# A second product order for the first output-projection pair, with the weight-block schedule, evacuation algebra and activation-block slots rearranged to match

A Trainium2 kernel in Tile, reviewed for correctness before it was run.

## The reference

~~~python
import jax, jax.numpy as jnp
from jax import lax
import numpy as np
D_MODEL = 2048
BATCH = 1
SEQ = 512
DEPTH = 1
CHUNK = 64
N_PREV = 8
N_BAND = N_PREV + 1
MEM_LEN = 256
HEAD_DIM = 128
W_A = 512
CONV_WIDTH = 3
H_B = 8
W_B = H_B * HEAD_DIM
H_M = 4
W_M = H_M * HEAD_DIM
N_BRANCH = 3
MAX_REL = 256
EPS = 1e-6
SPLIT_SIZES = (W_A, W_A, W_A, W_A,
               W_B, W_B, W_B, W_B,
               W_M, W_M,
               D_MODEL, D_MODEL, D_MODEL)
N_IN = sum(SPLIT_SIZES)
kernel_name = "hybrid_gated_conv_chunkattn_memory"
def rms_norm(x, g):
    xf = x.astype(jnp.float32)
    y = xf * lax.rsqrt(jnp.mean(xf * xf, axis=-1, keepdims=True) + EPS)
    return (y * g.astype(jnp.float32)).astype(x.dtype)
def short_conv_mixer(b, c, xin, conv_w):
    u = c * xin
    s = u.shape[1]
    up = jnp.pad(u, ((0, 0), (CONV_WIDTH - 1, 0), (0, 0)))
    y = up[:, 0:s] * conv_w[0]
    for tap in range(1, CONV_WIDTH):
        y = y + up[:, tap:tap + s] * conv_w[tap]
    return b * y
def relative_bias(rel_table):
    j = jnp.arange(N_BAND, dtype=jnp.int32)[:, None, None]
    iq = jnp.arange(CHUNK, dtype=jnp.int32)[None, :, None]
    ik = jnp.arange(CHUNK, dtype=jnp.int32)[None, None, :]
    rel = (N_PREV - j) * CHUNK + iq - ik
    idx = jnp.clip(rel, -MAX_REL, MAX_REL) + MAX_REL
    bias = rel_table[idx]
    return jnp.transpose(bias, (3, 1, 0, 2))[:, None]
def chunk_band_attention(q, k, v, q_g, k_g, rel_table):
    bsz, s, h, dh = q.shape
    nc = s // CHUNK
    q = rms_norm(q, q_g) * (dh ** -0.5)
    k = rms_norm(k, k_g)
    qc = q.reshape(bsz, nc, CHUNK, h, dh)
    pad = ((0, 0), (N_PREV, 0), (0, 0), (0, 0), (0, 0))
    kp = jnp.pad(k.reshape(bsz, nc, CHUNK, h, dh), pad)
    vp = jnp.pad(v.reshape(bsz, nc, CHUNK, h, dh), pad)
    scores = jnp.stack([jnp.einsum('bnqhd,bnkhd->bhnqk', qc, kp[:, j:j + nc])
                        for j in range(N_BAND)], axis=4).astype(jnp.float32)
    scores = scores + relative_bias(rel_table).astype(jnp.float32)
    valid = (jnp.arange(nc)[:, None] - N_PREV + jnp.arange(N_BAND)[None, :]) >= 0
    scores = jnp.where(valid.reshape(1, 1, nc, 1, N_BAND, 1), scores, -1e30)
    p = jax.nn.softmax(scores.reshape(bsz, h, nc, CHUNK, N_BAND * CHUNK), axis=-1)
    p = p.reshape(bsz, h, nc, CHUNK, N_BAND, CHUNK).astype(v.dtype)
    out = jnp.einsum('bhnqk,bnkhd->bnqhd', p[:, :, :, :, 0], vp[:, 0:nc])
    for j in range(1, N_BAND):
        out = out + jnp.einsum('bhnqk,bnkhd->bnqhd', p[:, :, :, :, j], vp[:, j:j + nc])
    return out.reshape(bsz, s, h * dh)
def memory_attention(q, mk, mv, q_g, k_g):
    bsz, s, h, dh = q.shape
    q = rms_norm(q, q_g) * (dh ** -0.5)
    mk = rms_norm(mk, k_g)
    sc = jnp.einsum('bshd,bmhd->bhsm', q, mk).astype(jnp.float32)
    p = jax.nn.softmax(sc, axis=-1).astype(mv.dtype)
    return jnp.einsum('bhsm,bmhd->bshd', p, mv).reshape(bsz, s, h * dh)
def setup_inputs(seed: int = 0) -> dict:
    key = jax.random.key(seed)
    ks = jax.random.split(key, 20)
    f32 = jnp.float32
    nrm = lambda k, shape, scale: jax.random.normal(k, shape, f32) * scale
    return {
        "x": nrm(ks[0], (BATCH, SEQ, D_MODEL), 1.0),
        "mem": nrm(ks[1], (BATCH, MEM_LEN, D_MODEL), 1.0),
        "norm_g": 1.0 + nrm(ks[2], (DEPTH, D_MODEL), 0.02),
        "w_in": nrm(ks[3], (DEPTH, D_MODEL, N_IN), D_MODEL ** -0.5),
        "b_gate": nrm(ks[4], (DEPTH, N_BRANCH, D_MODEL), 0.02),
        "conv_w": nrm(ks[5], (DEPTH, CONV_WIDTH, W_A), CONV_WIDTH ** -0.5),
        "q_norm_g": 1.0 + nrm(ks[6], (DEPTH, HEAD_DIM), 0.02),
        "k_norm_g": 1.0 + nrm(ks[7], (DEPTH, HEAD_DIM), 0.02),
        "rel_table": nrm(ks[8], (DEPTH, 2 * MAX_REL + 1, H_B), 0.5),
        "mem_norm_g": 1.0 + nrm(ks[9], (DEPTH, D_MODEL), 0.02),
        "w_mem_kv": nrm(ks[10], (DEPTH, D_MODEL, 2 * W_M), D_MODEL ** -0.5),
        "mq_norm_g": 1.0 + nrm(ks[11], (DEPTH, HEAD_DIM), 0.02),
        "mk_norm_g": 1.0 + nrm(ks[12], (DEPTH, HEAD_DIM), 0.02),
        "w_branch_a": nrm(ks[13], (DEPTH, W_A, D_MODEL), W_A ** -0.5),
        "w_branch_b": nrm(ks[14], (DEPTH, W_B, D_MODEL), W_B ** -0.5),
        "w_branch_m": nrm(ks[15], (DEPTH, W_M, D_MODEL), W_M ** -0.5),
        "w_out": nrm(ks[16], (DEPTH, D_MODEL, D_MODEL), (2.0 * DEPTH * D_MODEL) ** -0.5),
    }
def reference(x, mem, norm_g, w_in, b_gate, conv_w, q_norm_g, k_norm_g, rel_table,
              mem_norm_g, w_mem_kv, mq_norm_g, mk_norm_g, w_branch_a, w_branch_b,
              w_branch_m, w_out):
    bsz, s, _ = x.shape
    offsets = np.cumsum(SPLIT_SIZES)[:-1].tolist()
    for l in range(DEPTH):
        h = rms_norm(x, norm_g[l])
        proj = h @ w_in[l]
        (a_b, a_c, a_x, a_z, q, k, v, b_z, mq, m_z,
         g_a, g_b, g_m) = jnp.split(proj, offsets, axis=-1)
        ya = short_conv_mixer(a_b, a_c, a_x, conv_w[l]) * jax.nn.silu(a_z)
        ya = ya @ w_branch_a[l]
        yb = chunk_band_attention(q.reshape(bsz, s, H_B, HEAD_DIM),
                                  k.reshape(bsz, s, H_B, HEAD_DIM),
                                  v.reshape(bsz, s, H_B, HEAD_DIM),
                                  q_norm_g[l], k_norm_g[l], rel_table[l])
        yb = (yb * jax.nn.silu(b_z)) @ w_branch_b[l]
        mkv = rms_norm(mem, mem_norm_g[l]) @ w_mem_kv[l]
        mk, mv = jnp.split(mkv, 2, axis=-1)
        ym = memory_attention(mq.reshape(bsz, s, H_M, HEAD_DIM),
                              mk.reshape(bsz, MEM_LEN, H_M, HEAD_DIM),
                              mv.reshape(bsz, MEM_LEN, H_M, HEAD_DIM),
                              mq_norm_g[l], mk_norm_g[l])
        ym = (ym * jax.nn.silu(m_z)) @ w_branch_m[l]
        merged = (jax.nn.sigmoid(g_a + b_gate[l, 0]) * ya
                  + jax.nn.sigmoid(g_b + b_gate[l, 1]) * yb
                  + jax.nn.sigmoid(g_m + b_gate[l, 2]) * ym)
        x = x + merged @ w_out[l]
    return x
_drawn_inputs = setup_inputs
def setup_inputs(seed=0):
    import zlib
    import numpy as np
    out = dict(_drawn_inputs(seed))
    spreads = {}
    factors = {'norm_g': 5.846,
     'b_gate': 8.0,
     'q_norm_g': 64.0,
     'k_norm_g': 64.0,
     'rel_table': 35.968,
     'mem_norm_g': 64.0,
     'mq_norm_g': 64.0,
     'mk_norm_g': 64.0}
    for name, (base, spread) in spreads.items():
        noise = np.random.default_rng([zlib.crc32(name.encode()), seed]).standard_normal(out[name].shape)
        drawn = base * np.exp(spread * noise) if base else spread * noise
        out[name] = __import__('jax').numpy.asarray(drawn.astype(out[name].dtype))
    for name, factor in factors.items():
        out[name] = (out[name] * factor).astype(out[name].dtype)
    return out
~~~

## The kernel before

This version passed the check below.

~~~python
import heapq
from contextlib import ExitStack
import numpy as np
import concourse.bass as bass
import concourse.tile as tile
from concourse import mybir
from concourse.masks import make_identity
from concourse._compat import with_exitstack
F32 = mybir.dt.float32
F32R = mybir.dt.float32r
AF = mybir.ActivationFunctionType
ALU = mybir.AluOpType
AX = mybir.AxisListType
PSUM = bass.MemoryType.PSUM
P = 128
D = 2048
S = 512
MEM = 256
NK = D // P
NT = S // P
NMT = MEM // P
DH = 128
HB = 8
HM = 4
KB = 2
EPS = 1e-6
NEG = -1.0e30
ZLEN = 639
A_B, A_C, A_X, A_Z = 0, 512, 1024, 1536
C_Q, C_K, C_V, C_BZ = 2048, 3072, 4096, 5120
C_MQ, C_MZ = 6144, 6656
G_A, G_B, G_M = 7168, 9216, 11264
class Engine:
    def __init__(self, tc, engine):
        self.tc, self.engine, self.last = tc, engine, None
    def __getattr__(self, op):
        def call(*args, **kwargs):
            ins = getattr(self.engine, op)(*args, **kwargs)
            if self.last is not None:
                dep = mybir.DependencyInfo(mybir.DependencyClass.NoSync, mybir.DependencyReason.DATA)
                self.tc.add_manual_dep(ins.ins, self.last, dep, reason="in order")
            self.last = ins.ins.name
            return ins
        return call
class Step:
    def __init__(self, mm, split=None):
        self.mm, self.split = mm, split
        self.loads, self.adds, self.post = [], [], []
@with_exitstack
def trunk_layer(ctx: ExitStack, tc, x, mem, gx, gm, w_in, w_kv, bg, cw, hg, relz, w_a, w_b, w_m, w_o, out):
    nc = tc.nc
    PE, ACT, DVE = Engine(tc, nc.tensor), Engine(tc, nc.scalar), Engine(tc, nc.vector)
    POOL, SP = Engine(tc, nc.gpsimd), Engine(tc, nc.sync)
    cst = ctx.enter_context(tc.tile_pool(name="cst", bufs=1))
    big = ctx.enter_context(tc.tile_pool(name="big", bufs=1))
    ring = ctx.enter_context(tc.tile_pool(name="ring", bufs=12))
    wst = ctx.enter_context(tc.tile_pool(name="wst", bufs=3))
    cel = ctx.enter_context(tc.tile_pool(name="cel", bufs=12))
    two = ctx.enter_context(tc.tile_pool(name="two", bufs=2))
    sml = ctx.enter_context(tc.tile_pool(name="sml", bufs=3))
    psp = ctx.enter_context(tc.tile_pool(name="psp", bufs=8, space=PSUM))
    dram = ctx.enter_context(tc.tile_pool(name="dram", bufs=1, space=bass.MemoryType.DRAM))
    ident = cst.tile([P, P], F32, name="ident")
    make_identity(nc, ident)
    mhalf = cst.tile([P, 8], F32, name="mhalf")
    DVE.memset(mhalf, -0.5)
    gm_sb = cst.tile([P, NK], F32, name="gm_sb")
    gx_sb = cst.tile([P, NK], F32, name="gx_sb")
    cw_sb = cst.tile([P, 3, 4], F32, name="cw_sb")
    hg_sb = cst.tile([P, 4], F32, name="hg_sb")
    qg = cst.tile([P, 4], F32, name="qg")
    junk = cst.tile([P, S], F32, name="junk")
    rm = [cst.tile([P, 1], F32, name=f"rm{t}") for t in range(NMT)]
    def slot(i, name, shape=(P, 4, S), dtype=F32):
        return big.tile(list(shape), dtype, tag=f"s{i}", name=name)
    def cell(name, shape=(P, S)):
        return cel.tile(list(shape), F32, tag="c", name=name)
    def raw_tile(name, shape=(P, KB, S)):
        return ring.tile(list(shape), F32, tag="raw", name=name)
    def bank(name, shape=(P, S)):
        return psp.tile(list(shape), F32, tag="ps", name=name)
    steps, later, todo, at = [], [], [], {}
    clock, seq, budget = [0], [0], [0.0]
    LOAD, SPLIT, TASK = 6, 2, 1.35
    def after(n, fn):
        seq[0] += 1
        heapq.heappush(later, (clock[0] + n, seq[0], fn))
    def at_step(i, fn):
        at.setdefault(i, []).append(fn)
    def task(cost, fn):
        todo.append((cost, fn))
    def run_steps():
        for i in range(-LOAD, len(steps)):
            clock[0] = i
            if i + LOAD < len(steps):
                for fn in steps[i + LOAD].loads:
                    fn()
            if i >= 0:
                for fn in steps[i].adds:
                    fn()
            if 0 <= i + SPLIT < len(steps) and steps[i + SPLIT].split:
                steps[i + SPLIT].split()
            if i >= 0:
                steps[i].mm()
                for fn in steps[i].post:
                    fn()
            for fn in at.pop(i, []):
                fn()
            while later and later[0][0] <= i:
                heapq.heappop(later)[2]()
            budget[0] = min(budget[0] + TASK, TASK)
            while todo and budget[0] > 0:
                cost, fn = todo.pop(0)
                budget[0] -= cost
                fn()
        flush()
    def flush():
        while later or todo:
            if later:
                clock[0] = max(clock[0], later[0][0])
                heapq.heappop(later)[2]()
            else:
                todo.pop(0)[1]()
    def rstd_of(ss, n, scale, name, r=None):
        v = sml.tile([P, n], F32, tag="rv", name=f"v_{name}")
        DVE.tensor_scalar(v, ss, scale, EPS, ALU.mult, ALU.add)
        if r is None:
            r = sml.tile([P, n], F32, tag="rr", name=f"r_{name}")
        POOL.tensor_tensor(r, v, mhalf[:, :n], op=ALU.pow)
        t = sml.tile([P, n], F32, tag="rt", name=f"t_{name}")
        DVE.tensor_mul(t, r, r)
        DVE.tensor_mul(t, t, v)
        DVE.tensor_scalar(t, t, -0.5, 1.5, ALU.mult, ALU.add)
        DVE.tensor_mul(r, r, t)
        return r
    def squares(xt, name):
        ss4 = sml.tile([P, 4], F32, tag="ss4", name=f"ss4_{name}")
        for j in range(4):
            ACT.activation(junk, xt[:, j, :], AF.Square, accum_out=ss4[:, j:j + 1])
        return ss4
    def row_rstd(ss4, name, r=None):
        ss = sml.tile([P, 1], F32, tag="ss", name=f"ss_{name}")
        DVE.tensor_reduce(ss, ss4, axis=AX.X, op=ALU.add)
        return rstd_of(ss, 1, 1.0 / D, name, r)
    def split(hi, lo, f):
        ACT.copy(hi, f)
        DVE.tensor_tensor(lo, f, hi.bitcast(F32), op=ALU.subtract)
    def split_w(raw, name):
        hi = wst.tile([P, KB, S], F32R, tag="whi", name=f"whi_{name}")
        lo = wst.tile([P, KB, S], F32R, tag="wlo", name=f"wlo_{name}")
        split(hi, lo, raw)
        return hi, lo
    def load(src, name):
        raw = raw_tile(f"raw_{name}")
        SP.dma_start(raw, src.rearrange("(k p) n -> p k n", p=P))
        return raw
    def products(banks, w, acts, first, last, cont=False):
        whi, wlo = w
        for kk in range(KB):
            for t, ps in enumerate(banks):
                hi, lo = acts(kk, t)
                for i, (l, r) in enumerate(((hi, whi), (hi, wlo), (lo, whi))):
                    PE.matmul(ps, l, r[:, kk, :], start=first and kk == 0 and i == 0,
                              stop=last and kk == KB - 1 and i == 2, skip_group_check=cont)
    def slab(name, src, nk, act, nt, done):
        state = {}
        n = nk // KB
        for c in range(n):
            def do_load(c=c):
                state["raw", c] = load(src[c * KB * P:(c + 1) * KB * P, :], f"{name}_{c}")
            def do_split(c=c):
                state["w", c] = split_w(state["raw", c], f"{name}_{c}")
            def mm(c=c):
                if c == 0:
                    state["ps"] = [bank(f"ps_{name}_{t}") for t in range(nt)]
                products(state["ps"], state["w", c], lambda kk, t: act(c * KB + kk, t), c == 0, c == n - 1)
            st = Step(mm, do_split)
            st.loads.append(do_load)
            if c == n - 1:
                st.post.append(lambda: [done(t, state["ps"][t]) for t in range(nt)])
            steps.append(st)
    ORDER = ("P1", "P5", "P6", "P3", "P7", "P2", "P4")
    LEFT = {"P1": "A11", "P5": "S1", "P6": "S2", "P3": "S4", "P7": "S3", "P2": "A12", "P4": "A22"}
    def pair(name, left, w, done, bias=None):
        n = NK // 2 // KB
        s0 = len(steps)
        raw, ps, cs, st8 = {}, {}, {}, {}
        def loader(b, kh, nh, c):
            def fn():
                raw[b, c] = load(w(kh, nh, c), f"{name}_{b}{c}")
            return fn
        def sub(dst, a, b, c):
            return lambda: DVE.tensor_tensor(raw[dst, c], raw[a, c], raw[b, c], op=ALU.subtract)
        source = {"P1": "11", "P5": "11", "P6": "11", "P3": "22", "P7": "12", "P2": "21", "P4": "21"}
        key = {"P1": "X", "P5": "Z", "P6": "Y", "P3": "Z", "P7": "Y", "P2": "V", "P4": "Y"}
        def bias_of(i):
            return st8["bias"][:, i, :]
        def evac(p):
            b = ps[key[p]]
            new = lambda what: [cell(f"{what}_{name}{t}") for t in range(2)]
            if p == "P1":
                if bias is None:
                    cs["a"] = cs["b"] = new("pa")
                    for t in range(2):
                        ACT.copy(cs["a"][t], b[t])
                else:
                    cs["a"], cs["b"] = new("pa"), new("pb")
                    for t in range(2):
                        DVE.tensor_tensor(cs["a"][t], b[t], bias_of(0), op=ALU.add)
                        DVE.tensor_tensor(cs["b"][t], b[t], bias_of(1), op=ALU.add)
            if p == "P5":
                cs["f"] = new("pf")
                for t in range(2):
                    DVE.tensor_tensor(cs["f"][t], b[t], cs["b"][t], op=ALU.add)
            if p == "P6":
                cs["e"] = new("pe") if bias is None else cs["b"]
                for t in range(2):
                    DVE.tensor_tensor(cs["e"][t], b[t], cs["b"][t], op=ALU.add)
            if p == "P3":
                for t in range(2):
                    DVE.tensor_tensor(cs["e"][t], b[t], cs["e"][t], op=ALU.add)
                done(1, 0, cs["e"])
            if p == "P7":
                for t in range(2):
                    DVE.tensor_tensor(cs["f"][t], b[t], cs["f"][t], op=ALU.add)
                done(1, 2, cs["f"])
            if p == "P2":
                cs["g"] = new("pg")
                for t in range(2):
                    DVE.tensor_tensor(cs["g"][t], b[t], cs["a"][t], op=ALU.add)
                done(0, 0, cs["g"])
            if p == "P4":
                for t in range(2):
                    DVE.tensor_tensor(cs["a"][t], b[t], cs["a"][t], op=ALU.add)
                done(0, 2, cs["a"])
        for p in ORDER:
            for c in range(n):
                def do_split(p=p, c=c):
                    st8["w", p, c] = split_w(raw[source[p], c], f"{name}_{p}_{c}")
                def mm(p=p, c=c):
                    k = key[p]
                    if k not in ps:
                        ps[k] = [bank(f"ps{k}_{name}_{t}") for t in range(2)]
                    hi, lo = left(LEFT[p])
                    opens = p in ("P1", "P5", "P6", "P2")
                    def acts(kk, t):
                        kt, ts = c * KB + kk, slice(t * P, (t + 1) * P)
                        return hi[:, kt, ts], lo[:, kt, ts]
                    products(ps[k], st8["w", p, c], acts, opens and c == 0, c == n - 1, not opens)
                st = Step(mm, do_split)
                if c == n - 1:
                    st.post.append(lambda p=p: evac(p))
                steps.append(st)
        for c in range(n):
            steps[s0 + c].loads.append(loader("11", 0, 0, c))
            steps[s0 + 1 + c].loads.append(loader("12", 0, 1, c))
            steps[s0 + 7 + c].loads.append(loader("22", 1, 1, c))
            steps[s0 + 19 + c].loads.append(loader("21", 1, 0, c))
            steps[s0 + c].adds.append(sub("11", "12", "11", c))
            steps[s0 + 5 + c].adds.append(sub("11", "22", "11", c))
            steps[s0 + (10, 12, 14, 16)[c]].adds.append(sub("12", "22", "12", c))
            steps[s0 + (20, 21, 22, 24)[c]].adds.append(sub("21", "21", "11", c))
        if bias is not None:
            def load_bias():
                st8["bias"] = bias()
            steps[s0].loads.append(load_bias)
    S_OF = {"A11": (0, 1), "A12": (10, 11), "S3": (2, 3), "S1": (6, 8), "S4": (7, 12), "S2": (4, 5), "A22": (9, 13)}
    def piece(dst, src, t, j):
        SP.dma_start(dst[:, j, :], src[t * P:(t + 1) * P, j * S:(j + 1) * S])
    SP.dma_start(gm_sb, gm)
    mraw = [slot(2 + t, f"mem{t}") for t in range(NMT)]
    xraw = [slot((13, 9, 8, 6)[t], f"x{t}") for t in range(NT)]
    mT = []
    def first_loads(j):
        for t in range(NMT):
            piece(mraw[t], mem, t, j)
    first_loads(0)
    def mem_piece(t, k4):
        if not mT:
            for i in range(2):
                mT.append(slot(4 + i, f"mT{i}", (P, 8, MEM)))
        pt = bank(f"pt_mem{t}_{k4}", (P, 4, P))
        for j in range(4):
            PE.transpose(pt[:, j, :], mraw[t][:, k4, j * P:(j + 1) * P], ident)
        j = (k4 % 2) * 4
        DVE.tensor_tensor(mT[k4 // 2][:, j:j + 4, t * P:(t + 1) * P], pt,
                          gm_sb[:, 4 * k4:4 * k4 + 4].unsqueeze(2).broadcast_to([P, 4, P]), op=ALU.mult)
    def mem_rstd(t):
        row_rstd(squares(mraw[t], f"mem{t}"), f"mem{t}", rm[t])
    def heads_out(name, cells, t0, gcol, dst):
        st = {}
        n = len(cells)
        def sq(i, h2):
            if "ss" not in st:
                st["ss"] = sml.tile([P, 8], F32, tag="ss8", name=f"ss_{name}{t0}")
            for h in (2 * h2, 2 * h2 + 1):
                ACT.activation(junk[:, :DH], cells[i][:, h * DH:(h + 1) * DH], AF.Square,
                               accum_out=st["ss"][:, 4 * i + h:4 * i + h + 1])
        def rstd():
            st["r"] = rstd_of(st["ss"][:, :4 * n], 4 * n, 1.0 / DH, f"{name}{t0}")
        def scale(i):
            for h in range(4):
                hs = cells[i][:, h * DH:(h + 1) * DH]
                ACT.mul(hs, hs, st["r"][:, 4 * i + h:4 * i + h + 1])
        def turn(i):
            pt = bank(f"pq_{name}{t0 + i}", (P, 4, P))
            for h in range(4):
                PE.transpose(pt[:, h, :], cells[i][:, h * DH:(h + 1) * DH], ident)
            qt = cell(f"qt_{name}{t0 + i}", (P, 4, P))
            ACT.mul(qt, pt, gcol)
            after(2, lambda: SP.dma_start(dst(t0 + i), qt))
        for i in range(n):
            task(0.9, lambda i=i: sq(i, 0))
            task(0.9, lambda i=i: sq(i, 1))
        task(2.7, rstd)
        for i in range(n):
            task(1.1, lambda i=i: scale(i))
        for i in range(n):
            task(1.0, lambda i=i: turn(i))
    mk_d = dram.tile([P, HM, MEM], F32, name="mk_d")
    mv_d = dram.tile([P, NMT, S], F32, name="mv_d")
    mk_c = []
    def kv_steps():
        st = {"ps": {}}
        for c in range(NK // KB):
            for half in range(2):
                def do_load(c=c, half=half):
                    st["raw", c, half] = load(w_kv[c * KB * P:(c + 1) * KB * P, half * S:(half + 1) * S], f"kv{half}_{c}")
                def mm(c=c, half=half):
                    if c == 0:
                        st["ps"][half] = [bank(f"ps_kv{half}_{t}") for t in range(NMT)]
                    for k in range(c * KB, (c + 1) * KB):
                        for t, ps in enumerate(st["ps"][half]):
                            PE.matmul(ps, mT[k // 8][:, k % 8, t * P:(t + 1) * P], st["raw", c, half][:, k % KB, :],
                                      start=k == 0, stop=k == NK - 1)
                s = Step(mm)
                s.loads.append(do_load)
                if c == NK // KB - 1:
                    def post(half=half):
                        cells = []
                        for t in range(NMT):
                            kv = cell(f"kv{half}_{t}")
                            ACT.mul(kv, st["ps"][half][t], rm[t])
                            cells.append(kv)
                            if half:
                                after(2, lambda t=t, kv=kv: SP.dma_start(mv_d[:, t, :], kv))
                        if not half:
                            heads_out("mk", cells, 0, hg_sb[:, 3:4], lambda t: mk_d[:, :, t * P:(t + 1) * P])
                    s.post.append(post)
                steps.append(s)
    kv_steps()
    for j in range(1, 4):
        steps[j - 1].loads.append(lambda j=j: first_loads(j))
    steps[2].loads.append(lambda: [SP.dma_start(d, s) for d, s in ((gx_sb, gx), (hg_sb, hg), (cw_sb, cw))])
    for i in range(16):
        steps[3 + i // 2].loads.append(lambda i=i: piece(xraw[i // 4], x, i // 4, i % 4))
    for k4 in range(4):
        at_step((-3, 0, 3, 5)[k4], lambda k4=k4: [mem_piece(t, k4) for t in range(NMT)])
    for t in range(NMT):
        at_step(9 + t, lambda t=t: mem_rstd(t))
    at_step(5, lambda: DVE.tensor_scalar_mul(qg, hg_sb, float(DH) ** -0.5))
    class Blocks:
        def __init__(self, pre, slots, place):
            self.pre, self.slots, self.place, self.at, self.part = pre, slots, place, {}, {}
        def f(self, key, i):
            if key == (1, 1):
                if key not in self.part:
                    self.part[key] = [two.tile([P, 4, MEM], F32, tag="b", name=f"{self.pre}f_11{j}") for j in range(2)]
                return self.part[key][i]
            if key not in self.part:
                name = self.pre + "f_" + "".join(map(str, key))
                self.part[key] = slot(self.place[key], name, (P, 8, MEM))
            return self.part[key][:, 4 * i:4 * i + 4, :]
        def split(self, b, i, key):
            if b not in self.at:
                self.at[b] = [slot(n, f"{self.pre}{b}_{w}", (P, 8, MEM), F32R)
                              for n, w in zip(self.slots[b], ("hi", "lo"))]
            rows = slice(4 * i, 4 * i + 4)
            split(self.at[b][0][:, rows, :], self.at[b][1][:, rows, :], self.f(key, i))
        def combine(self, d, a, b, op, i):
            DVE.tensor_tensor(self.f(d, i), self.f(a, i), self.f(b, i), op=op)
        def do(self, what, i):
            if what == "s1":
                self.combine("S12", (0, 1), (1, 1), ALU.add, i)
            elif what == "s2":
                self.combine("S12", "S12", (0, 0), ALU.subtract, i)
            elif what == "s4":
                self.combine("S4", (1, 0), "S12", ALU.subtract, i)
            elif what == "s3":
                self.combine((0, 1), (0, 0), (0, 1), ALU.subtract, i)
            else:
                key = {"A11": (0, 0), "S1": "S12", "S2": "S12", "S4": "S4", "S3": (0, 1), "A12": (1, 0), "A22": (1, 1)}
                self.split(what, i, key[what])
        def left(self, b):
            return self.at[b]
    H = Blocks("h", S_OF, {(0, 0): 12, (0, 1): 13, (1, 0): 7, "S12": 9, "S4": 13})
    def x_norm(t):
        r = row_rstd(squares(xraw[t], f"x{t}"), f"x{t}")
        for j in range(4):
            if j % 2:
                ACT.mul(xraw[t][:, j, :], xraw[t][:, j, :], r)
            else:
                DVE.tensor_scalar_mul(xraw[t][:, j, :], xraw[t][:, j, :], r)
    def x_turn(t, k4):
        pt = bank(f"pt_x{t}_{k4}", (P, 4, P))
        for j in range(4):
            PE.transpose(pt[:, j, :], xraw[t][:, k4, j * P:(j + 1) * P], ident)
        DVE.tensor_tensor(H.f((k4 // 2, t // 2), k4 % 2)[:, :, (t % 2) * P:(t % 2 + 1) * P], pt,
                          gx_sb[:, 4 * k4:4 * k4 + 4].unsqueeze(2).broadcast_to([P, 4, P]), op=ALU.mult)
    for t in range(NT):
        b = 2 + 2 * t
        at_step(b, lambda t=t: x_norm(t))
        at_step(b + 1, lambda t=t: [x_turn(t, 0), x_turn(t, 1)])
        at_step(b + 2, lambda t=t: [x_turn(t, 2), x_turn(t, 3)])
    for i in range(2):
        for n, what in ((6 + i, "A11"), (8 + i, "A12"), (11, "s1"), (12, "s3"), (13, "S3"), (14, "S1"), (15, "s2"),
                        (16, "s4"), (17 + i, "S4"), (19 + i, "S2"), (22 + i, "A22")):
            at_step(n, lambda i=i, what=what: H.do(what, i))
    def w_pair(src, c0, c1=None):
        cols = (c0, c0 + S if c1 is None else c1)
        def w(kh, nh, c):
            r = (kh * NK // 2 + c * KB) * P
            return src[r:r + KB * P, cols[nh]:cols[nh] + S]
        return w
    q_d = dram.tile([P, HB, S], F32, name="q_d")
    k_d = dram.tile([P, HB, S], F32, name="k_d")
    v_d = dram.tile([P, NT, 2 * S], F32, name="v_d")
    z_d = dram.tile([P, NT, 2 * S], F32, name="z_d")
    mq_d = dram.tile([P, HM, S], F32, name="mq_d")
    mz_d = dram.tile([P, NT, S], F32, name="mz_d")
    y_d = dram.tile([P, 4, S], F32, name="y_d")
    wt_d = dram.tile([P, 4, S], F32, name="wt_d")
    g_d = [dram.tile([P, NT, D], F32, name=f"g_d{b}") for b in "abm"]
    def spill(dst, cells, t0, n=2):
        for i, c in enumerate(cells):
            after(n, lambda i=i, c=c: SP.dma_start(dst(t0 + i), c))
    def qk_done(name, gcol, d):
        def done(half, t0, cells):
            heads_out(f"{name}{half}", cells, t0, gcol, lambda t: d[:, 4 * half:4 * half + 4, t * P:(t + 1) * P])
        return done
    def silu(c, name):
        sg = cell(f"sg_{name}")
        ACT.activation(sg, c, AF.Sigmoid)
        DVE.tensor_mul(c, c, sg)
    def v_done(half, t0, cells):
        spill(lambda t: v_d[:, t, half * S:(half + 1) * S], cells, t0)
    def silu_out(cells, t0, dst, name):
        for i, c in enumerate(cells):
            task(0.7, lambda i=i, c=c: [silu(c, name), after(2, lambda: SP.dma_start(dst(t0 + i), c))])
    def bz_done(half, t0, cells):
        silu_out(cells, t0, lambda t: z_d[:, t, half * S:(half + 1) * S], "bz")
    def mqz_done(half, t0, cells):
        if half:
            silu_out(cells, t0, lambda t: mz_d[:, t, :], "mz")
        else:
            heads_out("mq", cells, t0, qg[:, 2:3], lambda t: mq_d[:, :, t * P:(t + 1) * P])
    pair("q", H.left, w_pair(w_in, C_Q), qk_done("q", qg[:, 0:1], q_d))
    pair("k", H.left, w_pair(w_in, C_K), qk_done("k", hg_sb[:, 1:2], k_d))
    pair("v", H.left, w_pair(w_in, C_V), v_done)
    kept, uT = {}, []
    def turned(c, name, put):
        pt = bank(f"pt_{name}", (P, 4, P))
        for j in range(4):
            PE.transpose(pt[:, j, :], c[:, j * P:(j + 1) * P], ident)
        put(pt)
    def conv():
        for j in range(4):
            u = uT[j // 2][:, j % 2, :]
            y = cell(f"cv{j}")
            ACT.mul(y, u, cw_sb[:, 2, j:j + 1])
            DVE.scalar_tensor_tensor(y[:, 1:], u[:, :S - 1], cw_sb[:, 1, j:j + 1], y[:, 1:], ALU.mult, ALU.add)
            DVE.scalar_tensor_tensor(y[:, 2:], u[:, :S - 2], cw_sb[:, 0, j:j + 1], y[:, 2:], ALU.mult, ALU.add)
            after(3, lambda j=j, y=y: SP.dma_start(y_d[:, j, :], y))
    def u_turn(t, c):
        if not uT:
            uT.extend(two.tile([P, 2, S], F32, tag="b", name=f"uT{i}") for i in range(2))
        def put(pt):
            for i in range(2):
                ACT.copy(uT[i][:, :, t * P:(t + 1) * P], pt[:, 2 * i:2 * i + 2, :])
        turned(c, f"u{t}", put)
        if t == NT - 1:
            task(1.5, conv)
    def cx_done(half, t0, cells):
        for i, c in enumerate(cells):
            t = t0 + i
            if half:
                kept["x", t] = c
            else:
                def go(t=t, c=c):
                    DVE.tensor_mul(c, c, kept["x", t])
                    task(0.8, lambda: u_turn(t, c))
                task(0.1, go)
    def w_turn(t, c):
        def put(pt):
            wt = cell(f"wt{t}", (P, 4, P))
            ACT.copy(wt, pt)
            after(2, lambda: SP.dma_start(wt_d[:, :, t * P:(t + 1) * P], wt))
        turned(c, f"w{t}", put)
    def bz_conv_done(half, t0, cells):
        for i, c in enumerate(cells):
            t = t0 + i
            if half:
                kept["z", t] = c
                task(0.7, lambda c=c: silu(c, "az"))
            else:
                def go(t=t, c=c):
                    DVE.tensor_mul(c, c, kept["z", t])
                    task(0.8, lambda: w_turn(t, c))
                task(0.1, go)
    pair("cx", H.left, w_pair(w_in, A_C, A_X), cx_done)
    pair("bz", H.left, w_pair(w_in, C_BZ), bz_done)
    pair("mqz", H.left, w_pair(w_in, C_MQ), mqz_done)
    pair("az", H.left, w_pair(w_in, A_B, A_Z), bz_conv_done)
    def gate_pair(br, i, gc):
        bi = "abm".index(br)
        def bias():
            b = two.tile([P, 2, S], F32, tag="b", name=f"bg_{br}{i}")
            row = bg[bi:bi + 1, i * 2 * S:(i + 1) * 2 * S]
            SP.dma_start(b, row.broadcast_to([P, 2 * S]).rearrange("p (a n) -> p a n", a=2))
            return b
        def done(half, t0, cells):
            for k, c in enumerate(cells):
                task(0.7, lambda k=k, c=c: [
                    ACT.activation(c, c, AF.Sigmoid),
                    after(1, lambda: SP.dma_start(g_d[bi][:, t0 + k, (2 * i + half) * S:(2 * i + half + 1) * S], c))])
        pair(f"g{br}{i}", H.left, w_pair(w_in, gc + 2 * S * i), done, bias)
    for br, gc in (("a", G_A), ("b", G_B), ("m", G_M)):
        for i in range(2):
            gate_pair(br, i, gc)
    n_h = len(steps)
    att = {}
    LAG_T, LAG_V = 2, 4
    def fetch(i, name, src, shape):
        att[name] = slot(i, name, shape)
        SP.dma_start(att[name], src)
    def fetches():
        for g in range(2):
            s = 4 * g
            hs, cs = slice(4 * g, 4 * g + 4), slice(g * S, (g + 1) * S)
            yield (s, f"q{g}", q_d[:, hs, :], (P, 4, S))
            yield (s + 1, f"k{g}", k_d[:, hs, :], (P, 4, S))
            yield (s + 2, f"v{g}", v_d[:, :, cs], (P, NT, S))
            yield (s + 3, f"z{g}", z_d[:, :, cs], (P, NT, S))
        yield (8, "mq", mq_d[:, :, :], (P, 4, S))
        yield (9, "mk", mk_d[:, :, :], (P, 4, MEM))
        yield (10, "mv", mv_d[:, :, :], (P, NMT, S))
        yield (11, "mz", mz_d[:, :, :], (P, NT, S))
    for i, args in enumerate(fetches()):
        at_step(n_h - 24 + (0, 0, 4, 4, 8, 8, 12, 12, 16, 16, 20, 20)[i], lambda args=args: fetch(*args))
    def bias_of(h):
        bias = cell(f"bias{h}")
        skew = dram.tile([P, ZLEN], F32, tag="skew", name=f"skew{h}", bufs=2)
        SP.dma_start(skew, relz[h:h + 1, :].broadcast_to([P, ZLEN]))
        SP.dma_start(bias, bass.AP(tensor=skew.tensor, offset=skew.offset + 127, ap=[[ZLEN - 1, P], [1, S]]))
        DVE.memset(bias[0:64, S - 64:], NEG)
        return bias
    units = [("b", h, t) for h in range(HB) for t in range(NT)] + [("m", h, t) for h in range(HM) for t in range(NT)]
    live = {}
    bias_h = {}
    def operands(kind, h):
        g, j = h // 4, h % 4
        if kind == "b":
            return att[f"q{g}"][:, j, :], att[f"k{g}"][:, j, :], att[f"v{g}"], att[f"z{g}"]
        return att["mq"][:, j, :], att["mk"][:, j, :], att["mv"], att["mz"]
    def scores(u):
        kind, h, t = units[u]
        n = (t + 1) * P if kind == "b" else MEM
        qT, kT, _, _ = operands(kind, h)
        ps = bank(f"psc_{kind}{u}")
        PE.matmul(ps[:, :n], qT[:, t * P:(t + 1) * P], kT[:, :n], start=True, stop=True)
        p = cell(f"p_{kind}{u}")
        nm = sml.tile([P, 1], F32, tag="nm", name=f"nm{u}")
        rs = sml.tile([P, 1], F32, tag="rs", name=f"rs{u}")
        if kind == "b":
            DVE.tensor_tensor_reduce(p[:, :n], ps[:, :n], bias_h[h][:, S - n:], -1.0, 3.0e38, ALU.add, ALU.min, nm)
            ACT.activation(p[:, :n], p[:, :n], AF.Exp, bias=nm, scale=-1.0, accum_out=rs)
        else:
            DVE.tensor_reduce(nm, ps[:, :n], axis=AX.X, op=ALU.max, negate=True)
            ACT.activation(p[:, :n], ps[:, :n], AF.Exp, bias=nm, accum_out=rs)
        live[u] = {"p": p, "rs": rs, "n": n}
    def turn(u):
        kind, h, t = units[u]
        L = live[u]
        ri = sml.tile([P, 1], F32, tag="ri", name=f"ri{u}", bufs=6)
        DVE.reciprocal(ri, L["rs"])
        pt = bank(f"ptp_{kind}{u}")
        for kt in range(L["n"] // P):
            PE.transpose(pt[:, kt * P:(kt + 1) * P], L["p"][:, kt * P:(kt + 1) * P], ident)
        pT = cell(f"pT_{kind}{u}")
        ACT.copy(pT[:, :L["n"]], pt[:, :L["n"]])
        L.update(ri=ri, pT=pT)
    def values(u):
        kind, h, t = units[u]
        L, j = live.pop(u), h % 4
        _, _, v, z = operands(kind, h)
        js, nt = slice(j * DH, (j + 1) * DH), L["n"] // P
        po = bank(f"po_{kind}{u}", (P, DH))
        for kt in range(nt):
            PE.matmul(po, L["pT"][:, kt * P:(kt + 1) * P], v[:, kt, js], start=(kt == 0), stop=(kt == nt - 1))
        DVE.scalar_tensor_tensor(z[:, t, js], po, L["ri"], z[:, t, js], ALU.mult, ALU.mult)
    ysp = {}
    def y_turn(name, z, t, a, b):
        if name not in ysp:
            ysp[name] = (slot(a, f"{name}_hi", dtype=F32R), slot(b, f"{name}_lo", dtype=F32R))
        pt = bank(f"pt_{name}{t}", (P, 4, P))
        for j in range(4):
            PE.transpose(pt[:, j, :], z[:, t, j * DH:(j + 1) * DH], ident)
        ts = slice(t * P, (t + 1) * P)
        hi, lo = ysp[name][0][:, :, ts], ysp[name][1][:, :, ts]
        ACT.copy(hi, pt)
        DVE.tensor_tensor(lo, pt, hi.bitcast(F32), op=ALU.subtract)
    def att_step(u):
        def mm():
            if u < len(units):
                kind, h, t = units[u]
                if kind == "b" and t == 0:
                    for k in ((0, 1) if h == 0 else (h + 1,)):
                        if k < HB:
                            bias_h[k] = bias_of(k)
                scores(u)
            if 0 <= u - LAG_T < len(units):
                turn(u - LAG_T)
            if 0 <= u - LAG_V < len(units):
                values(u - LAG_V)
        return mm
    ends = {16: ("yb0", "z0", 12, 13), 32: ("yb1", "z1", 0, 1), 48: ("ym", "mz", 2, 3)}
    for u in range(len(units) + LAG_V):
        st = Step(att_step(u))
        e = u - LAG_V + 1
        if e in ends:
            name, z, a, b = ends[e]
            st.post.append(lambda name=name, z=z, a=a, b=b: [
                after(1 + t // 2, lambda t=t: y_turn(name, att[z], t, a, b)) for t in range(NT)])
        steps.append(st)
    def ya_of():
        ysp["ya"] = (slot(4, "ya_hi", dtype=F32R), slot(5, "ya_lo", dtype=F32R))
        for i in range(2):
            a, b = raw_tile(f"yT{i}"), raw_tile(f"wT{i}")
            SP.dma_start(a, y_d[:, 2 * i:2 * i + 2, :])
            SP.dma_start(b, wt_d[:, 2 * i:2 * i + 2, :])
            def go(i=i, a=a, b=b):
                DVE.tensor_mul(a, a, b)
                split(ysp["ya"][0][:, 2 * i:2 * i + 2, :], ysp["ya"][1][:, 2 * i:2 * i + 2, :], a)
            after(6 + 2 * i, go)
    at_step(n_h + 40, ya_of)
    def act_y(names):
        def act(k, t):
            hi, lo = ysp[names[k // 4]]
            ts = slice(t * P, (t + 1) * P)
            return hi[:, k % 4, ts], lo[:, k % 4, ts]
        return act
    mg = {}
    M_SLOT = (6, 7, 8, 9)
    def branch(br, n, src, nk, names, first, end):
        bi = "abm".index(br)
        ns = slice(n * S, (n + 1) * S)
        g = {}
        s0 = len(steps)
        def get_g():
            for t in range(NT):
                g[t] = cell(f"g_{br}{n}_{t}")
                SP.dma_start(g[t], g_d[bi][:, t, ns])
        def done(t, ps):
            if first:
                if t == 0:
                    mg[n] = slot(M_SLOT[n], f"mg{n}")
                DVE.tensor_tensor(mg[n][:, t, :], ps, g[t], op=ALU.mult)
                return
            DVE.tensor_tensor(g[t], ps, g[t], op=ALU.mult)
            DVE.tensor_tensor(mg[n][:, t, :], mg[n][:, t, :], g[t], op=ALU.add)
            if end is not None:
                after(1, lambda: end(n, t))
        slab(f"w{br}{n}", src[:, ns], nk, act_y(names), NT, done)
        steps[s0 + 1].loads.append(get_g)
    M = Blocks("m", {"A11": (4, 5), "S1": (0, 1), "S2": (12, 13), "S4": (2, 3), "S3": (10, 7), "A12": (9, 8),
                     "A22": (6, 11)}, {(0, 0): 10, (0, 1): 11, (1, 0): 6, "S12": 7, "S4": 8})
    def m_turn(n, t):
        pt = bank(f"pt_m{n}_{t}", (P, 4, P))
        for j in range(4):
            PE.transpose(pt[:, j, :], mg[n][:, t, j * P:(j + 1) * P], ident)
        ACT.copy(M.f((n // 2, t // 2), n % 2)[:, :, (t % 2) * P:(t % 2 + 1) * P], pt)
    n_c = len(steps)
    for n in range(4):
        branch("a", n, w_a, 4, ("ya",), True, None)
        branch("m", n, w_m, HM, ("ym",), False, None)
        branch("b", n, w_b, HB, ("yb0", "yb1"), False, m_turn)
    n_o = len(steps)
    for n, what, i in ((-7, "A11", 0), (-6, "A11", 1), (-2, "s1", 0), (1, "S1", 0), (1, "s1", 1), (1, "S1", 1),
                       (3, "s2", 0), (3, "s2", 1), (4, "s4", 0), (4, "S2", 0), (5, "s4", 1), (5, "S2", 1),
                       (7, "S4", 0), (8, "S4", 1), (10, "s3", 0), (10, "s3", 1), (11, "S3", 0), (12, "S3", 1),
                       (14, "A12", 0), (15, "A12", 1), (18, "A22", 0), (19, "A22", 1)):
        at_step(n_o + n, lambda what=what, i=i: M.do(what, i))
    def out_pair(i):
        xs = {}
        def done(half, t0, cells):
            ns = slice((2 * i + half) * S, (2 * i + half + 1) * S)
            for k, c in enumerate(cells):
                ts = slice((t0 + k) * P, (t0 + k + 1) * P)
                xr = xs.pop((half, t0 + k))
                DVE.tensor_tensor(c, c, xr, op=ALU.add)
                SP.dma_start(out[ts, ns], c)
        def get_x(half, t0):
            ns = slice((2 * i + half) * S, (2 * i + half + 1) * S)
            for t in (t0, t0 + 1):
                xs[half, t] = cell(f"xr{i}")
                SP.dma_start(xs[half, t], x[t * P:(t + 1) * P, ns])
        s0 = len(steps)
        pair(f"o{i}", M.left, w_pair(w_o, 2 * S * i), done)
        for n, args in ((15, (1, 0)), (19, (1, 2)), (23, (0, 0)), (27, (0, 2))):
            steps[s0 + n].loads.append(lambda args=args: get_x(*args))
    for i in range(2):
        out_pair(i)
    run_steps()
def kernel(x, mem, norm_g, w_in, b_gate, conv_w, q_norm_g, k_norm_g, rel_table,
           mem_norm_g, w_mem_kv, mq_norm_g, mk_norm_g, w_branch_a, w_branch_b, w_branch_m, w_out):
    import concourse.bacc as bacc
    from concourse.bass_utils import run_bass_kernel_spmd as run
    def cols(v, n):
        return np.ascontiguousarray(np.asarray(v).reshape(n, P).T)
    rev = np.asarray(rel_table)[0, ::-1, :].T
    relz = np.concatenate([np.repeat(rev[:, :1], 255, axis=1), rev[:, :384]], axis=1)
    ins = {
        "x": np.asarray(x)[0],
        "mem": np.asarray(mem)[0],
        "gx": cols(norm_g, NK),
        "gm": cols(mem_norm_g, NK),
        "w_in": np.asarray(w_in)[0],
        "w_kv": np.asarray(w_mem_kv)[0],
        "bg": np.asarray(b_gate)[0],
        "cw": np.asarray(conv_w)[0].reshape(3, 4, P).transpose(2, 0, 1),
        "hg": np.stack([np.asarray(g)[0] for g in (q_norm_g, k_norm_g, mq_norm_g, mk_norm_g)], axis=1),
        "relz": relz,
        "w_a": np.asarray(w_branch_a)[0],
        "w_b": np.asarray(w_branch_b)[0],
        "w_m": np.asarray(w_branch_m)[0],
        "w_o": np.asarray(w_out)[0],
    }
    nc = bacc.Bacc("TRN2", target_bir_lowering=False, num_devices=1, dynamic_dma_scratch_size=2048)
    arrays, args = {}, []
    for name, a in ins.items():
        a = np.ascontiguousarray(a)
        arrays[f"in_{name}"] = a
        args.append(nc.dram_tensor(f"in_{name}", a.shape, mybir.dt.from_np(a.dtype), kind="ExternalInput").ap())
    args.append(nc.dram_tensor("out_y", (S, D), F32, kind="ExternalOutput").ap())
    with tile.TileContext(nc) as tc:
        trunk_layer(tc, *args)
    r = run(nc, [arrays], core_ids=[0])
    return r.results[0]["out_y"].reshape(1, S, D)
~~~

## The change

The first `w_o` pair gets its own order of the seven Winograd products, `EARLY`, in which P7 directly follows P1, so that the block that needs the last merged rows for its full sum can be prepared later. P7 now opens the shared Y banks and P6 accumulates on top. The cell `d` = P1 − P7 recovers P1 + P6 once P6 has been added. Weight block 22 is loaded earlier, the T2 and T3 subtractions move, and the `M` operand blocks receive new slots and split times to suit the new order.

~~~diff
--- before.py
+++ after.py
@@ -179,10 +179,12 @@
             if c == n - 1:
                 st.post.append(lambda: [done(t, state["ps"][t]) for t in range(nt)])
             steps.append(st)
     ORDER = ("P1", "P5", "P6", "P3", "P7", "P2", "P4")
+    EARLY = ("P1", "P7", "P5", "P6", "P3", "P2", "P4")
     LEFT = {"P1": "A11", "P5": "S1", "P6": "S2", "P3": "S4", "P7": "S3", "P2": "A12", "P4": "A22"}
-    def pair(name, left, w, done, bias=None):
+    def pair(name, left, w, done, bias=None, order=ORDER):
+        early = order is EARLY
         n = NK // 2 // KB
         s0 = len(steps)
         raw, ps, cs, st8 = {}, {}, {}, {}
         def loader(b, kh, nh, c):
@@ -212,16 +214,24 @@
                 cs["f"] = new("pf")
                 for t in range(2):
                     DVE.tensor_tensor(cs["f"][t], b[t], cs["b"][t], op=ALU.add)
             if p == "P6":
-                cs["e"] = new("pe") if bias is None else cs["b"]
+                cs["e"] = cs["d"] if early else new("pe") if bias is None else cs["b"]
                 for t in range(2):
-                    DVE.tensor_tensor(cs["e"][t], b[t], cs["b"][t], op=ALU.add)
+                    DVE.tensor_tensor(cs["e"][t], b[t], cs["d" if early else "b"][t], op=ALU.add)
+                if early:
+                    for t in range(2):
+                        DVE.tensor_tensor(cs["f"][t], b[t], cs["f"][t], op=ALU.add)
+                    done(1, 2, cs["f"])
             if p == "P3":
                 for t in range(2):
                     DVE.tensor_tensor(cs["e"][t], b[t], cs["e"][t], op=ALU.add)
                 done(1, 0, cs["e"])
-            if p == "P7":
+            if p == "P7" and early:
+                cs["d"] = new("pd")
+                for t in range(2):
+                    DVE.tensor_tensor(cs["d"][t], cs["b"][t], b[t], op=ALU.subtract)
+            elif p == "P7":
                 for t in range(2):
                     DVE.tensor_tensor(cs["f"][t], b[t], cs["f"][t], op=ALU.add)
                 done(1, 2, cs["f"])
             if p == "P2":
@@ -232,18 +242,18 @@
             if p == "P4":
                 for t in range(2):
                     DVE.tensor_tensor(cs["a"][t], b[t], cs["a"][t], op=ALU.add)
                 done(0, 2, cs["a"])
-        for p in ORDER:
+        for p in order:
             for c in range(n):
                 def do_split(p=p, c=c):
                     st8["w", p, c] = split_w(raw[source[p], c], f"{name}_{p}_{c}")
                 def mm(p=p, c=c):
                     k = key[p]
                     if k not in ps:
                         ps[k] = [bank(f"ps{k}_{name}_{t}") for t in range(2)]
                     hi, lo = left(LEFT[p])
-                    opens = p in ("P1", "P5", "P6", "P2")
+                    opens = p in ("P1", "P5", "P2", "P7" if early else "P6")
                     def acts(kk, t):
                         kt, ts = c * KB + kk, slice(t * P, (t + 1) * P)
                         return hi[:, kt, ts], lo[:, kt, ts]
                     products(ps[k], st8["w", p, c], acts, opens and c == 0, c == n - 1, not opens)
@@ -253,13 +263,17 @@
                 steps.append(st)
         for c in range(n):
             steps[s0 + c].loads.append(loader("11", 0, 0, c))
             steps[s0 + 1 + c].loads.append(loader("12", 0, 1, c))
-            steps[s0 + 7 + c].loads.append(loader("22", 1, 1, c))
+            steps[s0 + (2 if early else 7) + c].loads.append(loader("22", 1, 1, c))
             steps[s0 + 19 + c].loads.append(loader("21", 1, 0, c))
             steps[s0 + c].adds.append(sub("11", "12", "11", c))
-            steps[s0 + 5 + c].adds.append(sub("11", "22", "11", c))
-            steps[s0 + (10, 12, 14, 16)[c]].adds.append(sub("12", "22", "12", c))
+            if early:
+                steps[s0 + 1 + c].adds.append(sub("12", "22", "12", c))
+                steps[s0 + (8, 9, 10, 12)[c]].adds.append(sub("11", "22", "11", c))
+            else:
+                steps[s0 + 5 + c].adds.append(sub("11", "22", "11", c))
+                steps[s0 + (10, 12, 14, 16)[c]].adds.append(sub("12", "22", "12", c))
             steps[s0 + (20, 21, 22, 24)[c]].adds.append(sub("21", "21", "11", c))
         if bias is not None:
             def load_bias():
                 st8["bias"] = bias()
@@ -671,10 +685,10 @@
             if end is not None:
                 after(1, lambda: end(n, t))
         slab(f"w{br}{n}", src[:, ns], nk, act_y(names), NT, done)
         steps[s0 + 1].loads.append(get_g)
-    M = Blocks("m", {"A11": (4, 5), "S1": (0, 1), "S2": (12, 13), "S4": (2, 3), "S3": (10, 7), "A12": (9, 8),
-                     "A22": (6, 11)}, {(0, 0): 10, (0, 1): 11, (1, 0): 6, "S12": 7, "S4": 8})
+    M = Blocks("m", {"A11": (4, 5), "S3": (2, 3), "S1": (0, 1), "S2": (12, 13), "S4": (10, 11), "A12": (9, 7),
+                     "A22": (6, 8)}, {(0, 0): 10, (0, 1): 11, (1, 0): 6, "S12": 7, "S4": 8})
     def m_turn(n, t):
         pt = bank(f"pt_m{n}_{t}", (P, 4, P))
         for j in range(4):
             PE.transpose(pt[:, j, :], mg[n][:, t, j * P:(j + 1) * P], ident)
@@ -684,12 +698,12 @@
         branch("a", n, w_a, 4, ("ya",), True, None)
         branch("m", n, w_m, HM, ("ym",), False, None)
         branch("b", n, w_b, HB, ("yb0", "yb1"), False, m_turn)
     n_o = len(steps)
-    for n, what, i in ((-7, "A11", 0), (-6, "A11", 1), (-2, "s1", 0), (1, "S1", 0), (1, "s1", 1), (1, "S1", 1),
-                       (3, "s2", 0), (3, "s2", 1), (4, "s4", 0), (4, "S2", 0), (5, "s4", 1), (5, "S2", 1),
-                       (7, "S4", 0), (8, "S4", 1), (10, "s3", 0), (10, "s3", 1), (11, "S3", 0), (12, "S3", 1),
-                       (14, "A12", 0), (15, "A12", 1), (18, "A22", 0), (19, "A22", 1)):
+    for n, what, i in ((-7, "A11", 0), (-6, "A11", 1), (-2, "s1", 0), (-1, "s3", 0), (1, "s1", 1), (1, "s3", 1),
+                       (0, "S3", 0), (2, "S3", 1), (3, "S1", 0), (4, "S1", 1), (5, "s2", 0), (5, "s2", 1),
+                       (7, "s4", 0), (8, "s4", 1), (9, "S2", 0), (10, "S2", 1),
+                       (12, "S4", 0), (13, "S4", 1), (16, "A12", 0), (17, "A12", 1), (20, "A22", 0), (21, "A22", 1)):
         at_step(n_o + n, lambda what=what, i=i: M.do(what, i))
     def out_pair(i):
         xs = {}
         def done(half, t0, cells):
@@ -704,9 +718,9 @@
             for t in (t0, t0 + 1):
                 xs[half, t] = cell(f"xr{i}")
                 SP.dma_start(xs[half, t], x[t * P:(t + 1) * P, ns])
         s0 = len(steps)
-        pair(f"o{i}", M.left, w_pair(w_o, 2 * S * i), done)
+        pair(f"o{i}", M.left, w_pair(w_o, 2 * S * i), done, order=ORDER if i else EARLY)
         for n, args in ((15, (1, 0)), (19, (1, 2)), (23, (0, 0)), (27, (0, 2))):
             steps[s0 + n].loads.append(lambda args=args: get_x(*args))
     for i in range(2):
         out_pair(i)
~~~

## The check

The check is the build for the chip, then a run in the instruction-level simulator with its race detector on. The run must end, and the outputs must be finite and agree with the reference within bounds. The ways it can end:

A. it passes
B. a data race: two accesses to the same memory (SBUF, PSUM or DRAM) that nothing orders, a PSUM bank conflict among them
C. a semaphore race: a wait that different increments can meet, or an increment or clear that is not ordered with a wait and can change what the wait sees
D. deadlock or hang: instructions wait on each other for ever, whether the build finds the cycle, the simulator stops, or the run times out
E. NaN or inf turns up in an output or on the way
F. wrong values: finite, but they differ from the reference by more than the check allows
G. a read of memory that was never written or still holds another tile's data, or an access out of bounds
H. the build refuses the kernel: no space, an operand or instruction that the hardware rules do not allow, or a check of the builder such as low-precision accumulation
I. the chip stops the program with an error

## The review, before the run

Every engine is chained in program order by `Engine`. A slot therefore deadlocks only if the tiles live at some program point exceed `bufs`, or a one-buffer slot is rewritten before its last reader. Steps below are relative to the pair's `s0` = `n_o`. At iteration i the loads of i+6 run first, then adds of i, split of i+2, mm of i, post, `at`, and `later`.

**Algebra.**
- P7 opens Y, and `d` = P1−P7.
- P5 gives f = P5+P1.
- After P6, Y = P7+P6, so e = Y+d = P1+P6 and f = P1+P5+P6+P7 = C22.
- P3 accumulates on P5 in Z, and e+Z = C12.
- P2 gives C11. P4 adds to Y, and a+Y = C21.
- `a` is `b` when `bias` is None, and nothing writes it before P4. The extra P7 cancellation costs only fp32 rounding.

**PSUM.**
- `opens` names P1, P5, P2 and P7, so P6, P3 and P4 run with `start` false on banks that still hold their partial sums.
- The DVE read of Y after step 7 precedes P6's writes at step 12, and Tile orders them.
- Y and Z together hold four of eight banks. Each DVE operation has one PSUM input, because the other operand is a cell.

**Weight blocks, chunk c.**
- The P1 split is at c−2. T1 is at c, and it reads block 12 before T3 overwrites that block at 1+c.
- The P7 split is at 2+c. The P5 split of T1 is at 6..9.
- T2 is at 8, 9, 10, 12, after each P5 split and before the P6 splits at 10..13.
- The P3 split of block 22 is at 14..17. T4 is at 20, 21, 22, 24, before the P4 splits at 22..25 and after the P2 splits at 18..21.

**`raw` ring, 12 buffers (tightest count).**
- Block 11 loads at −6..−3, block 12 at −5..−2, and block 22 now at −4..−1.
- The last slab tile is split at −3. Live counts after the loads run 5, 6, 8, 10, 11, 12.
- Twelve is reached at −1 and fits exactly. Block 12 is freed at 2..5, before block 21 loads at 13..16, which gives at most 12 again.
- The next pair begins loading at 22 with six tiles live.

**Cells, 12 buffers.** `a` comes at 3, `d` at 7, xr(1,0) at 9, f at 11 and xr(1,2) at 13, a peak of 10. `done(1, 2, …)` now runs at 15, and its `xs` entries were loaded at 13. `done(1, 0, …)` runs at 19 and was loaded at 9.

**`M` values.**
- s1 reads (0,1) at −2 and 1. s3 overwrites it at −1 and, later in the same list, at 1.
- s1 for i=1 needs `m_turn(3)`, which runs in the `later` phase of step 0.
- S3 splits at 0 and 2 for use from 4. S1 splits at 3 and 4, before s2 at 5, for use from 8.
- S2 splits at 9 and 10 for use from 12. S4 splits at 12 and 13 for 16. A12 splits at 16 and 17 for 20. A22 splits at 20 and 21 for 24.

**`M` slots, one buffer each.**
- 2 and 3 (`ym`) are free after −5. 0, 1, 12 and 13 (`yb`) are free after −1.
- 10 holds (0,0), last read by s2 at 5. 11 holds (0,1), last read by the S3 split at 2. S4 takes both at 12.
- 9 holds mg3, finished at step 0. 7 holds S12, last read by the S2 split at 10. A12 takes both at 16.
- 6 holds (1,0), last read by the A12 split at 17. 8 holds the fp32 S4, last read at 13. A22 takes both at 20.
- The seven hi/lo pairs use all 14 slots once, so the second pair finds every operand resident.

The place that deserves the least trust is the `raw` ring, which sits at its limit with no spare buffer. It still closes, because the last slab tile is released before the twelfth load.

A 93%, B 1%, C 0.5%, D 2.5%, E 0.5%, F 1.5%, G 0.5%, H 0.4%, I 0.1%.

Forecast: A

## The result

The version passed the check. It also gave the right result on a Trainium2 chip.

## An earlier try

An earlier version of this change read memory that it had not written, or went out of bounds:

~~~text
RuntimeError: Attempt to read data for sbuf tensor mf_111_10249 (id: 1643) accessed memory that's potentially conflicting with
  - bg_m1_7497 (line 531, id: 1141)
~~~

From that version to this one:

~~~diff
--- before.py
+++ after.py
@@ -699,8 +699,8 @@
         branch("m", n, w_m, HM, ("ym",), False, None)
         branch("b", n, w_b, HB, ("yb0", "yb1"), False, m_turn)
     n_o = len(steps)
-    for n, what, i in ((-7, "A11", 0), (-6, "A11", 1), (-2, "s1", 0), (-1, "s3", 0), (0, "s1", 1), (0, "s3", 1),
-                       (1, "S3", 0), (2, "S3", 1), (3, "S1", 0), (4, "S1", 1), (5, "s2", 0), (5, "s2", 1),
+    for n, what, i in ((-7, "A11", 0), (-6, "A11", 1), (-2, "s1", 0), (-1, "s3", 0), (1, "s1", 1), (1, "s3", 1),
+                       (0, "S3", 0), (2, "S3", 1), (3, "S1", 0), (4, "S1", 1), (5, "s2", 0), (5, "s2", 1),
                        (7, "s4", 0), (8, "s4", 1), (9, "S2", 0), (10, "S2", 1),
                        (12, "S4", 0), (13, "S4", 1), (16, "A12", 0), (17, "A12", 1), (20, "A22", 0), (21, "A22", 1)):
         at_step(n_o + n, lambda what=what, i=i: M.do(what, i))
~~~

## Why

The change holds because each operand is written, in code order, before the step that reads it, and each slot is given up before its next tenant writes. `Engine` chains every engine in program order, so code order decides the slots.

**The operand schedule decided it.** `run_steps` runs `for fn in at.pop(i, [])` before `while later and later[0][0] <= i`. The last `b` slab for n = 3 ends at step `n_o - 1`. Its `after(1, lambda: end(n, t))` therefore places `m_turn(3, t)` in the `later` phase of step `n_o`. The s1 combine for i = 1 reads `(1, 1)` at index 1, which only `m_turn(3, 2)` and `m_turn(3, 3)` write.

The earlier try had `(0, "s1", 1)`. The combine ran in the `at` phase of `n_o`, one phase too early, and read `mf_111` before its first write. `mf_111` and `bg_m1` share tag `"b"` in the two-buffer pool `two`, which is why the tool named `bg_m1`. The passing version has `(1, "s1", 1), (1, "s3", 1)` and moves S3 for i = 0 to step 0. That split reads only `(0, 1)` at index 0, which `s3` finished at −1. Within step 1, `s1` is listed before `s3`, so it reads `(0, 1)` before `s3` overwrites it in place.

**Slots.** S3 now takes slots 2 and 3, whose `ym` operands are last used at −5. S4 takes 10 and 11 at step 12, after `s2` reads `(0, 0)` at 5 and S3 reads `(0, 1)` at 2. The old entry `"S3": (10, 7)` with the new times would place S3's `ACT.copy(hi, f)` at step 0 ahead of the `s2` read of `(0, 0)` at step 5. The copy would wait for slot 10. S3's own DVE subtract would wait for the copy, and `s2` stands behind that subtract in the DVE chain, so slot 10 could never be released (not run).

**PSUM.** P7 opens Y, because of `"P7" if early else "P6"`, and P6 continues with `start` false. Each bank tile of the pair is [128, 512] fp32, a full 2 KiB, so no second group shares its bank. Had P6 stayed in `opens` beside P7, it would have overwritten P7's sum. Y would then hold P6 alone, and `d` would add P1 − P7 to it, giving finite wrong numbers (not run).

**Evacuation.** `d` is P1 − P7, and after P6 the bank holds P7 + P6. Their sum is P1 + P6, the same `e` as before. `f` gains P6 + P7 on top of P5 + P1. `cs["a"]` and `cs["b"]` are the same cells here and, once P1 has filled them, are not written again until P4.

**Weight blocks.** T1 on chunk c runs at step c and reads block 12. T3 overwrites block 12 at 1 + c. T2 runs at 8, 9, 10 and 12, for each chunk after its P5 split (6 to 9) and before its P6 split (10 to 13).

**Ring.** Loading block 22 early brings the `raw` ring to exactly 12 live tiles at step −1. One more live tile there would make the load wait for a P7 split that comes later in code (not run).

The evidence does not isolate these places: the only failing run shown concerns the operand schedule. It also shows nothing about whether the new order is faster.

## On a chip

The kernel also gave the right result on a Trainium2 chip, so its numbers there are not in doubt for that run. The Trainium skill's PSUM page says a mistake in the opening flags of an accumulation group raises no error on the chip and shows only as wrong results, so there the P7 and P6 flags rest on the comparison with the reference. Nothing shown gives a time on the chip.

## The review in hindsight

The forecast of A was right. The deciding step was "s1 for i=1 needs `m_turn(3)`, which runs in the `later` phase of step 0." Together with the placement of that combine at step 1, it closes exactly the fault on which the earlier try failed.

The weighing was less good. The review named the `raw` ring as the place of least trust and gave D five times the chance of G. The failure that had happened nearby was a G, in the operand schedule, where the margin is a single step. The review stated the phase order but did not say that one step earlier would read an unwritten tile.

One count is loose. For block 21 the review says the ring reaches "at most 12 again". Counting the P3 splits at 14 to 17 against the loads at 13 to 16 gives at most 10. The bound is true and changes nothing in the conclusion.

## What to carry to other kernels

When a hand-written step table is rearranged, find the phase within the step in which each producer runs, not only its step number. Here a callback queued with `after` ran behind the table entries of the same step, and an entry one step earlier read a tile before its first write. When products that share a PSUM bank change order, move the opening flag to the new first one, since the Trainium skill's PSUM page says such a mistake raises no error.
